# A change to a kernel

A Trainium2 kernel in Tile. Each change is traced through the code before it is run; then its result is given, and at the end why.

## The inputs

From the reference program:

~~~python
D_MODEL = 1024
BATCH = 1
SEQ = 512
DEPTH = 2
GRID_W = 64
CTX_LEN = 256
CHUNK = 128
A_GROUPS = 4
A_W = D_MODEL // 2
A_GROUP_DIM = A_W // A_GROUPS
B_HEAD_DIM = 64
B_W = D_MODEL // 2
B_HEADS = B_W // B_HEAD_DIM
WIN_H = 8
WIN_W = 16
MIX_IN = 2 * A_W + 3 * B_W
MIX_OUT = A_W + B_W
CONV_K = 31
CONV_W = D_MODEL
FFN = 4 * D_MODEL
N_EVEN = (DEPTH + 1) // 2
N_ODD = DEPTH // 2
EPS = 1e-6
NEG = -1e30
kernel_name = "hybrid_gmlp_natten_conformer_dit"
_drawn_inputs = setup_inputs
def setup_inputs(seed: int = 0) -> dict:
    key = jax.random.key(seed)
    ks = jax.random.split(key, 24)
    f32 = jnp.float32
    nrm = lambda k, shape, s: jax.random.normal(k, shape, f32) * s
    D = D_MODEL
    return {
        "x": nrm(ks[0], (BATCH, SEQ, D), 1.0),
        "c": nrm(ks[1], (BATCH, D), 1.0),
        "ctx": nrm(ks[2], (BATCH, CTX_LEN, D), 1.0),
        "c_ctx": nrm(ks[3], (D,), 1.0),
        "w_mod": nrm(ks[4], (DEPTH, D, 6 * D), 0.5 * D ** -0.5),
        "b_mod": nrm(ks[5], (DEPTH, 6 * D), 0.02),
        "norm_g": 1.0 + nrm(ks[6], (DEPTH, 2, D), 0.05),
        "w_in": nrm(ks[7], (N_EVEN, D, MIX_IN), D ** -0.5),
        "w_out": nrm(ks[8], (N_EVEN, MIX_OUT, D), MIX_OUT ** -0.5),
        "ln_v_g": 1.0 + nrm(ks[9], (N_EVEN, A_W), 0.05),
        "w_sp": nrm(ks[10], (N_EVEN, A_GROUPS, CHUNK, CHUNK), CHUNK ** -0.5),
        "b_sp": 1.0 + nrm(ks[11], (N_EVEN, A_GROUPS, CHUNK), 0.1),
        "rpb": nrm(ks[12], (N_EVEN, B_HEADS, 2 * WIN_H - 1, 2 * WIN_W - 1), 0.1),
        "w_pw1": nrm(ks[13], (N_ODD, D, 2 * CONV_W), D ** -0.5),
        "b_pw1": nrm(ks[14], (N_ODD, 2 * CONV_W), 0.02),
        "w_dw": nrm(ks[15], (N_ODD, CONV_K, CONV_W), CONV_K ** -0.5),
        "b_dw": nrm(ks[16], (N_ODD, CONV_W), 0.02),
        "ln_c_g": 1.0 + nrm(ks[17], (N_ODD, CONV_W), 0.05),
        "ln_c_b": nrm(ks[18], (N_ODD, CONV_W), 0.02),
        "w_pw2": nrm(ks[19], (N_ODD, CONV_W, D), CONV_W ** -0.5),
        "b_pw2": nrm(ks[20], (N_ODD, D), 0.02),
        "w_ff1": nrm(ks[21], (DEPTH, D, FFN), D ** -0.5),
        "w_ff2": nrm(ks[22], (DEPTH, FFN, D), FFN ** -0.5),
        "final_g": 1.0 + nrm(ks[23], (D,), 0.05),
    }
def setup_inputs(seed=0):
    import zlib
    import numpy as np
    out = dict(_drawn_inputs(seed))
    spreads = {}
    factors = {'ctx': 129.424,
     'ln_v_g': 7.194,
     'b_sp': 3.472,
     'rpb': 52.464,
     'b_pw1': 8.0,
     'b_dw': 8.0,
     'ln_c_g': 6.062,
     'ln_c_b': 28.23,
     'b_pw2': 8.0,
     'c_ctx': 8.0}
    for name, (base, spread) in spreads.items():
        noise = np.random.default_rng([zlib.crc32(name.encode()), seed]).standard_normal(out[name].shape)
        drawn = base * np.exp(spread * noise) if base else spread * noise
        out[name] = __import__('jax').numpy.asarray(drawn.astype(out[name].dtype))
    for name, factor in factors.items():
        out[name] = (out[name] * factor).astype(out[name].dtype)
    return out
~~~

## The kernel

This version passes the check below.

~~~python
import math
from collections import deque
from contextlib import ExitStack
import numpy as np
import concourse.bass as bass
import concourse.tile as tile
from concourse import mybir
from concourse._compat import with_exitstack
F32 = mybir.dt.float32
F32R = mybir.dt.float32r
AF = mybir.ActivationFunctionType
ALU = mybir.AluOpType
AX = mybir.AxisListType
P = 128
D = 1024
KC = D // P
T = 512
TC = 256
H = T // 2
EPS = 1e-6
NEG = -1e30
CONV_K = 31
PAD = CONV_K // 2
VECTOR_CONV = (1, 2, 3)
V_BMOD = 0
V_NG = V_BMOD + 96
V_FG = V_NG + 32
V_LNV = V_FG + 8
V_BPW1 = V_LNV + 4
V_WDW = V_BPW1 + 16
V_BDW = V_WDW + 8 * CONV_K
V_LCG = V_BDW + 8
V_LCB = V_LCG + 8
V_BPW2 = V_LCB + 8
NV = V_BPW2 + 8
C_ID = 0
C_ANTI = C_ID + P
C_HEAD = C_ANTI + P
C_TAP = C_HEAD + 2
C_MASK = C_TAP + 32
NC_ = C_MASK + 3 * 256
KSTART = [0, 8, 24, 32]
KKIND = [0, 1, 1, 2]
SHIFT = [0, -8, -8, -16]
@with_exitstack
def body(ctx: ExitStack, tc: tile.TileContext, I: dict, out: bass.AP):
    nc = tc.nc
    act, dve, pool, pe, sync = nc.scalar, nc.vector, nc.gpsimd, nc.tensor, nc.sync
    ctx.enter_context(tc.manual_schedule())
    cp = ctx.enter_context(tc.tile_pool(name="consts", bufs=1))
    wp = ctx.enter_context(tc.tile_pool(name="weights", bufs=1))
    bp = ctx.enter_context(tc.tile_pool(name="blocks", bufs=1))
    pp = ctx.enter_context(tc.tile_pool(name="psum", bufs=8, space=bass.MemoryType.PSUM))
    uid = [0]
    def nm(s):
        uid[0] += 1
        return f"{s}_{uid[0]}"
    def bank():
        return pp.tile([P, 512], F32, tag="ps", name=nm("ps"))
    def blk(dt=F32, s="b"):
        return bp.tile([P, 512], dt, tag="blk", name=nm(s), bufs=18)
    def slot(dt=F32, cols=512, s="t"):
        return bp.tile([P, cols], dt, tag="tmp", name=nm(s), bufs=6)
    def small(cols=8, s="sm"):
        return bp.tile([P, cols], F32, tag="small", name=nm(s), bufs=24)
    FULL = [(0, T)]
    HALVES = [(0, H), (H, T)]
    def mm3(ps, w, a, first, last):
        pe.matmul(ps, w[0], a[0], start=first, stop=False)
        pe.matmul(ps, w[1], a[0], start=False, stop=False)
        pe.matmul(ps, w[0], a[1], start=False, stop=last)
    def split(hi, lo, src, e=None, el=None):
        (e or act.copy)(hi, src)
        (el or dve).tensor_tensor(lo, src, hi.bitcast(F32), op=ALU.subtract)
    class Pieces:
        def __init__(self, parts):
            self.parts = parts
        def __getitem__(self, at):
            _, k, c = at
            return self.parts[k // 2][:, k % 2, c]
    class Weights:
        def __init__(self, srcs):
            self.srcs = srcs
            self.raws, self.his, self.extra = {}, {}, {}
            self.loaded = self.cut = self.used = self.freed = 0
        def load(self):
            n = self.loaded
            if n >= len(self.srcs):
                return
            self.loaded += 1
            t = wp.tile([P, KC, 256], F32, tag="raw", name=nm("raw"), bufs=2)
            sync.dma_start(t, self.srcs[n].rearrange("p (k c) -> p k c", c=256))
            self.raws[n] = t
        def pieces(self, n=1, el=None):
            for _ in range(n):
                i, q = divmod(self.cut, 4)
                held = sum(t not in self.extra for t in range(self.freed, i))
                if i >= self.loaded or (held > 1 and i not in self.extra):
                    return
                if q == 0:
                    if i in self.extra:
                        parts = self.extra[i]()
                    else:
                        hl = [wp.tile([P, KC, 256], F32R, tag=t, name=nm(t), bufs=2) for t in ("whi", "wlo")]
                        parts = [[t[:, 2 * j : 2 * j + 2, :] for j in range(4)] for t in hl]
                    self.his[i] = tuple(Pieces(t) for t in parts)
                hi, lo = self.his[i]
                e = (dve, pool)[q % 2] if el == "both" else el
                split(hi.parts[q], lo.parts[q], self.raws[i][:, 2 * q : 2 * q + 2, :], el=e)
                self.cut += 1
                if q == 3:
                    del self.raws[i]
                    self.load()
        def use(self):
            i = self.used
            self.used += 1
            while self.cut < 4 * (i + 1):
                before = self.cut
                self.pieces()
                assert self.cut > before
            return self.his.pop(i)
        def free(self):
            self.freed += 1
    ff_srcs = []
    for l in range(2):
        s = [I["w_ff1"][l, i] for i in range(4)]
        for g in range(1, 4):
            f1 = [I["w_ff1"][l, 4 * g + i] for i in range(4)]
            f2 = [I["w_ff2"][l, g - 1, i] for i in range(4)]
            s += [f1[0]] + (f2 + f1[1:] if g < 3 else f2[:3] + f1[1:] + f2[3:])
        ff_srcs.append(s + [I["w_ff2"][l, 3, i] for i in range(4)])
    w_in = I["w_in"]
    W = Weights([w_in[i] for i in (4, 5, 8, 9, 6, 7, 2, 3, 0, 1)] + [I["w_out"][i] for i in range(4)]
                + ff_srcs[0] + [I["w_pw1"][i] for i in range(8)] + [I["w_pw2"][i] for i in range(4)]
                + ff_srcs[1])
    aux = deque()
    def work(us):
        while aux and us > 0:
            queue = aux[0]
            cost, go = queue.popleft()
            go()
            us -= cost
            if not queue:
                aux.popleft()
            elif len(aux) > 1:
                aux[0], aux[1] = aux[1], aux[0]
    def steps(m, w, c, acts, evac, t0=0, t1=T, ks=range(KC), every=2):
        ks = list(ks)
        ps = bank()[:, : t1 - t0]
        for n, k in enumerate(ks):
            mm3(ps, (w[0][:, k, c : c + P], w[1][:, k, c : c + P]),
                (acts[k][0][:, t0:t1], acts[k][1][:, t0:t1]), n == 0, n == len(ks) - 1)
            if n % every == every - 1 and n < len(ks) - 1:
                yield
        evac(m, ps, t0, t1)
        yield
    def run(gen):
        for _ in gen:
            pass
    def together(ms, acts, evac, t0=0, t1=T, ks=range(KC), hook=None):
        ks = list(ks)
        pss = [bank()[:, : t1 - t0] for _ in ms]
        for n, k in enumerate(ks):
            a = acts[k][0][:, t0:t1], acts[k][1][:, t0:t1]
            for (m, w, c), ps in zip(ms, pss):
                pe.matmul(ps, w[0][:, k, c : c + P], a[0], start=n == 0, stop=False)
                pe.matmul(ps, w[1][:, k, c : c + P], a[0], start=False, stop=False)
            for (m, w, c), ps in zip(ms, pss):
                pe.matmul(ps, w[0][:, k, c : c + P], a[1], start=False, stop=n == len(ks) - 1)
            if hook:
                hook(n)
        return [lambda m=m, ps=ps: evac(m, ps, t0, t1) for (m, w, c), ps in zip(ms, pss)]
    def chunk(m, w, c, acts, evac, us, ks=range(KC), t0=0, t1=T, np_=2, el=None):
        ks = list(ks)
        ps = bank()[:, : t1 - t0]
        for n, k in enumerate(ks):
            mm3(ps, (w[0][:, k, c : c + P], w[1][:, k, c : c + P]),
                (acts[k][0][:, t0:t1], acts[k][1][:, t0:t1]), n == 0, n == len(ks) - 1)
        W.pieces(np_, el)
        work(us)
        evac(m, ps, t0, t1)
    ma = ExitStack()
    mpa = ma.enter_context(tc.tile_pool(name="mixer_a", bufs=1))
    def aslot(dt=F32, s="a"):
        return mpa.tile([P, 512], dt, tag="ablk", name=nm(s), bufs=12)
    cc = slot(cols=KC * 32, s="cc").rearrange("p (k m) -> p k m", m=32)
    sync.dma_start(cc, I["cc"])
    x0 = []
    for k in range(KC):
        t = aslot(s="x0")
        x0.append(t)
        sync.dma_start(t, I["xT"][:, k, :])
    st = ExitStack()
    sp = st.enter_context(tc.tile_pool(name="start", bufs=1))
    wmA = []
    def graw():
        return wp.tile([P, 2048], F32, tag="graw", name=nm("graw"), bufs=1)
    def load_wmA(i):
        w = graw() if i == 0 else sp.tile([P, 2048], F32, name=f"wmA{i}")
        sync.dma_start(w, I["wmA"][i])
        wmA.append(w.rearrange("p (k n) -> p k n", k=2))
    vec = cp.tile([P, NV], F32, name="vec")
    sync.dma_start(vec, I["vec"])
    kon = cp.tile([P, NC_], F32, name="kon")
    sync.dma_start(kon[:, :C_MASK], I["kon"][:, :C_MASK])
    for i in range(4):
        load_wmA(i)
    W.load()
    W.load()
    for i in range(4, 8):
        load_wmA(i)
    sync.dma_start(kon[:, C_MASK:], I["kon"][:, C_MASK:])
    ctile = []
    for k in range(0, KC, 2):
        t = aslot(s="ctx")
        sync.dma_start(t.rearrange("p (a b) -> p a b", b=TC), I["ctxT"][:, k : k + 2, :])
        ctile += [t[:, :TC], t[:, TC:]]
    ident = kon[:, C_ID : C_ID + P]
    anti = kon[:, C_ANTI : C_ANTI + P]
    ones = cp.tile([P, P], F32, name="ones")
    pool.memset(ones, 1.0)
    epsc = cp.tile([P, 1], F32, name="epsc")
    pool.memset(epsc, EPS)
    expo = cp.tile([P, 2], F32, name="expo")
    pool.memset(expo, -0.5)
    eps4 = cp.tile([P, 1], F32, name="eps4")
    pool.memset(eps4, 4 * EPS)
    def vcol(base, i, n=1):
        return vec[:, base + i : base + i + n]
    def preload(func):
        act.activation(small(1, "pre"), epsc, func)
    mods = {}
    class SumSq:
        def __init__(self, e=None):
            self.acc = self.late = None
            self.e = e or dve
        def add(self, src, t0, t1):
            if self.acc is None:
                self.acc = blk(s="acc")
                self.done = 0
            if self.done < t1:
                assert self.done == t0
                self.done = t1
                act.activation(self.acc[:, t0:t1], src, AF.Square)
                return
            sq = slot(cols=t1 - t0, s="sq")
            act.activation(sq, src, AF.Square)
            self.flush()
            self.late = sq, t0, t1
        def flush(self):
            if self.late:
                sq, t0, t1 = self.late
                self.e.tensor_tensor(self.acc[:, t0:t1], self.acc[:, t0:t1], sq, op=ALU.add)
                self.late = None
        def total(self, t0, t1):
            self.flush()
            self.ps = bank()[:, : t1 - t0]
            pe.matmul(self.ps, ones, self.acc[:, t0:t1], start=True, stop=True)
        def rstd(self, t0, t1):
            r = slot(cols=t1 - t0, s="rstd")
            act.activation(r, self.ps, AF.Sqrt, bias=epsc, scale=1.0 / D)
            dve.reciprocal(r, r)
            return r
    def gain(norm, s):
        t = small(8, "gs")
        dve.scalar_tensor_tensor(t, s, 1.0, vcol(V_NG, norm * 8, 8), op0=ALU.add, op1=ALU.mult)
        return t
    def modulate(items, r, alt):
        low = None
        for k, (src, gs, sh, hi, lo) in enumerate(items):
            t = slot(cols=src.shape[-1], s="t")
            dve.scalar_tensor_tensor(t, src, gs, r, op0=ALU.mult, op1=ALU.mult)
            if alt(k):
                act.activation(t, t, AF.Identity, bias=sh)
                act.copy(hi, t)
            else:
                act.activation(hi, t, AF.Identity, bias=sh)
            if low:
                low()
            def low(t=t, sh=sh, hi=hi, lo=lo, k=k):
                if alt(k):
                    pool.tensor_tensor(lo, t, hi.bitcast(F32), op=ALU.subtract)
                else:
                    dve.scalar_tensor_tensor(lo, t, sh, hi.bitcast(F32), op0=ALU.add, op1=ALU.subtract)
            yield
        low()
        yield
    def pair(s="h"):
        return blk(F32R, s + "hi"), blk(F32R, s + "lo")
    sc = blk(s="sc")[:, : KC * 32].rearrange("p (k m) -> p k m", m=32)
    act.activation(sc, cc, AF.Silu)
    ss = SumSq()
    for k in range(KC):
        ss.add(x0[k], 0, T)
    ss.total(0, T)
    r0 = ss.rstd(0, T)
    modA, gsA = [], []
    pmod = {}
    def mod_products(f, k0, k1):
        if k0 == 0:
            pmod[f] = bank()[:, :256]
        for k in range(k0, k1):
            for g in range(4):
                pe.matmul(pmod[f][32 * g : 32 * g + 32, :], sc[:, k, :],
                          wmA[4 * f + k // 2][:, k % 2, g * 256 : (g + 1) * 256],
                          start=k == 0, stop=k == KC - 1)
    def mod_columns(f):
        pm = pmod[f]
        ms = slot(cols=256, s="ms")
        act.copy(ms, pm)
        pmt = bank()[:, :256]
        for j in range(2):
            pe.transpose(pmt[:, j * P : (j + 1) * P], ms[:, j * P : (j + 1) * P], ident)
        m = cp.tile([P, 2, 2, 4], F32, name=f"modA{f}")
        gs = cp.tile([P, 2, 4], F32, name=f"gsA{f}")
        bm = vcol(V_BMOD, 0, 16).rearrange("p (s f g j) -> p f s g j", s=2, f=2, g=2)[:, f]
        for v in range(2):
            dve.tensor_tensor(
                m[:, v].rearrange("p s (g j) -> p s g j", g=2),
                pmt.rearrange("p (j s g m) -> p m s g j", j=2, s=2, g=2)[:, v], bm, op=ALU.add)
            dve.scalar_tensor_tensor(gs[:, v, :], m[:, v, 1, :], 1.0, vcol(V_NG, 4 * f, 4),
                                     op0=ALU.add, op1=ALU.mult)
        modA.append(m)
        gsA.append(gs)
    def colA(v, k):
        f, j = divmod(k, 4)
        return gsA[f][:, v, j : j + 1], modA[f][:, v, 0, j : j + 1]
    h = [pair() for _ in range(KC)]
    q0 = [bank() for _ in range(4)]
    def first_products(k0, k1):
        for k in range(k0, k1):
            for n in range(4):
                w, c = wqk[n // 2], (n % 2) * P
                mm3(q0[n], (w[0][:, k, c : c + P], w[1][:, k, c : c + P]), h[k], k == 0, k == KC - 1)
    def first_operand(f):
        return modulate([(x0[k], *colA(0, k), h[k][0], h[k][1]) for k in range(4 * f, 4 * f + 4)], r0,
                        lambda k: False)
    mod_products(0, 0, 8)
    mod_columns(0)
    mod = first_operand(0)
    next(mod)
    W.pieces(1)
    next(mod)
    W.pieces(4)
    run(mod)
    W.pieces(3)
    wqk = {0: W.use(), 1: W.use()}
    first_products(0, 3)
    mod_products(1, 0, 6)
    first_products(3, 4)
    mod_products(1, 6, 8)
    cs = SumSq(pool)
    for k in range(KC):
        cs.add(ctile[k], 0, TC)
    mod_columns(1)
    mod = first_operand(1)
    next(mod)
    cB = cp.tile([P, D], F32, name="cB")
    for i in range(2):
        pb = bank()
        for k in range(4):
            dgc = slot(cols=P, s="dgc")
            pool.tensor_scalar(dgc, ident, sc[:, 4 * i + k, 0:1], None, op0=ALU.mult)
            pe.matmul(pb[:, k * P : (k + 1) * P], ones, dgc, start=True, stop=True)
        act.copy(cB[:, i * 512 : (i + 1) * 512], pb)
    run(mod)
    st.close()
    first_products(4, 5)
    cs.total(0, TC)
    rc = cs.rstd(0, TC)
    first_products(5, 8)
    gemv_srcs = [(0, 2), (0, 3), (0, 4), (0, 5)] + [(1, q) for q in range(6)]
    for l, q in gemv_srcs:
        mods[(l, q)] = cp.tile([P, 8], F32, name=f"mod{l}{q}")
    gemv_tile = {}
    gpool = [None, 1]
    gs_ = ExitStack()
    def gemv_load(i):
        if i < 40:
            if gpool[0] and i % 2:
                t = gpool[0].tile([P, 2048], F32, tag="graw2", name=nm("graw2"), bufs=1)
            else:
                t = graw()
            sync.dma_start(t, I["wmB"][i])
            gemv_tile[i] = t
    def gemv(j):
        i, e = divmod(j, 2)
        l, q = gemv_srcs[j // 8]
        wv = gemv_tile[i][:, e * D : (e + 1) * D]
        dve.tensor_tensor_reduce(
            out=wv, in0=wv, in1=cB, scale=1.0, scalar=vcol(V_BMOD, l * 48 + q * 8 + j % 8),
            op0=ALU.mult, op1=ALU.add, accum_out=mods[(l, q)][:, j % 8 : j % 8 + 1])
        if e:
            del gemv_tile[i]
            while gpool[1] < (i + 3 if gpool[0] else i + 2):
                gemv_load(gpool[1])
                gpool[1] += 1
    def queue_gemv(j0, j1):
        jobs = [(1.2, lambda j=j: gemv(j)) for j in range(j0, j1)]
        if aux:
            aux[0].extend(jobs)
        else:
            aux.append(deque(jobs))
    mix = ExitStack()
    mp = mix.enter_context(tc.tile_pool(name="mixer", bufs=1))
    def mslot(dt=F32, s="m"):
        return mp.tile([P, 512], dt, tag="mblk", name=nm(s), bufs=14)
    def perm(t):
        return t.rearrange("p (b r c) -> p r b c", b=8, r=8)
    def tok(t):
        return t.rearrange("p (r b c) -> p r b c", b=8, r=8)
    q_s, k_s, kc_s, v_s = {}, {}, {}, {}
    def evac_qk(m, ps, t0, t1):
        kind, p_ = m
        if kind == "q":
            for e in range(2):
                t = slot(s="qt")
                act.activation(perm(t), tok(ps), AF.Copy, scale=kon[:, C_HEAD + e : C_HEAD + e + 1])
                pr = (aslot(F32R, "qh"), aslot(F32R, "ql"))
                split(pr[0], pr[1], t, dve.tensor_copy)
                q_s[2 * p_ + e] = pr
        else:
            t = slot(s="kt")
            act.copy(perm(t), tok(ps))
            pr = (mslot(F32R, "kh"), mslot(F32R, "kl"))
            split(pr[0], pr[1], t, dve.tensor_copy)
            k_s[p_] = pr
    hc = []
    for k in range(KC):
        t = mslot(F32R, "hc")
        hc.append((t[:, :TC], t[:, TC:]))
    run(modulate([(ctile[k], *colA(1, k), hc[k][0], hc[k][1]) for k in range(KC)], rc, lambda k: k % 2 == 1))
    preload(AF.Exp)
    for n in range(4):
        evac_qk(("qk"[n % 2], n // 2), q0[n], 0, T)
    def ctx_k(p_, w, c):
        ps = bank()[:, :TC]
        for k in range(KC):
            mm3(ps, (w[0][:, k, c : c + P], w[1][:, k, c : c + P]), hc[k], k == 0, k == KC - 1)
            if k == 3:
                yield
        t = mslot(F32R, "kc")
        act.copy(t[:, :TC], ps)
        dve.tensor_tensor(t[:, TC:], ps, t[:, :TC].bitcast(F32), op=ALU.subtract)
        kc_s[p_] = (t[:, :TC], t[:, TC:])
        yield
    def turn_v(m, t):
        v = mp.tile([P, 7, P], F32, tag="vtok", name=nm("vtok"), bufs=2)
        pa, pb = bank(), bank()
        for i in range(4):
            pe.transpose(pa[:, i * P : (i + 1) * P], t[:, i * P : (i + 1) * P], ident)
        for i in range(3):
            pe.transpose(pb[:, i * P : (i + 1) * P], t[:, i * P + 64 : (i + 1) * P + 64], ident)
        act.copy(v[:, 0:4, :].rearrange("p a b -> p (a b)"), pa)
        act.copy(v[:, 4:7, :].rearrange("p a b -> p (a b)"), pb[:, : 3 * P])
        v_s[m] = v
    later = deque()
    def evac_v(m, ps, t0, t1):
        t = aslot(s="vt")
        act.copy(perm(t), tok(ps))
        later.append(lambda: turn_v(m, t))
    def do_later():
        while later:
            later.popleft()()
    vc = [mp.tile([P, 512], F32, tag="vc", name=f"vc{i}", bufs=2) for i in range(2)]
    def ctx_v(i, w, n):
        ps = bank()[:, :256]
        for k in range(KC):
            hh, hl = hc[k][0][:, n * P : (n + 1) * P], hc[k][1][:, n * P : (n + 1) * P]
            pe.matmul(ps, hh, w[0][:, k, :], start=k == 0, stop=False)
            pe.matmul(ps, hl, w[0][:, k, :], start=False, stop=False)
            pe.matmul(ps, hh, w[1][:, k, :], start=False, stop=k == KC - 1)
            if k == 3:
                yield
        act.copy(vc[n][:, i * 256 : (i + 1) * 256], ps)
        yield
    def values(i):
        w = W.use()
        for e in range(2):
            yield from steps(2 * i + e, w, e * P, h, evac_v)
        yield from ctx_v(i, w, 0)
        if i == 0:
            do_later()
        yield from ctx_v(i, w, 1)
        W.free()
    def project(p_):
        w = W.use()
        yield from steps(("q", p_), w, 0, h, evac_qk)
        yield from steps(("k", p_), w, P, h, evac_qk)
        yield from ctx_k(p_, w, P)
        W.free()
    biases = mp.tile([P, 13, 256], F32, name="biases")
    pool.memset(biases[:, 12, :], 0.0)
    def load_bias(hd):
        rev = mp.tile([P, 272], F32, tag="rev", name=nm("rev"), bufs=2)
        src = I["rpb"]
        for b in range(2):
            sync.dma_start(
                rev[64 * b : 64 * b + 64, :265],
                bass.AP(src.tensor, src.offset + hd * 465 + 8 * b, [[31, 8], [1, 8], [1, 265]]))
        return rev
    def head_bias(hd, rev):
        ps = bank()
        pe.matmul(ps[:, :265], anti, rev[:, :265], start=True, stop=True)
        bt = biases[:, 3 * (hd % 4) : 3 * (hd % 4) + 3, :]
        for kind, sh in enumerate((0, -8, -16)):
            for b in range(2):
                o = 16 + sh + 16 * b
                dve.tensor_tensor(
                    bt[:, kind, 128 * b : 128 * b + 128].rearrange("p (b r c) -> p b r c", r=8, c=8),
                    ps[:, o : o + 248].rearrange("p (r w) -> p r w", w=31)[:, :, :16].rearrange(
                        "p r (b c) -> p b r c", c=8),
                    kon[:, C_MASK + kind * 256 + 128 * b : C_MASK + kind * 256 + 128 * b + 128].rearrange(
                        "p (b r c) -> p b r c", r=8, c=8),
                    op=ALU.add)
    gmv = mp.tile([P, 4, 4, 2], F32, name="gmv")
    gn, u_s = {}, {}
    def gelu2(dst, ps, n):
        t = slot(cols=n, s="gelu")
        act.activation(t, ps, AF.Square, scale=math.sqrt(0.044715))
        dve.scalar_tensor_tensor(t, t, 1.0, ps, op0=ALU.add, op1=ALU.mult)
        act.activation(t, t, AF.Tanh, scale=math.sqrt(2.0 / math.pi))
        dve.scalar_tensor_tensor(dst, t, 1.0, ps, op0=ALU.add, op1=ALU.mult)
    def gate(i):
        w = W.use()
        for n in range(4):
            ps = bank()[:, :256]
            for k in range(KC):
                hh, hl = h[k][0][:, n * P : (n + 1) * P], h[k][1][:, n * P : (n + 1) * P]
                pe.matmul(ps, hh, w[0][:, k, :], start=k == 0, stop=False)
                pe.matmul(ps, hl, w[0][:, k, :], start=False, stop=False)
                pe.matmul(ps, hh, w[1][:, k, :], start=False, stop=k == KC - 1)
                if k == 3:
                    yield
            if i == 0:
                gn[n] = mslot(s="gn")
            gt = gn[n][:, i * 256 : (i + 1) * 256]
            gelu2(gt, ps, 256)
            for e in range(2):
                bs = small(6, "bs")
                dve.bn_stats(bs, gt[:, e * P : (e + 1) * P])
                dve.bn_aggr(gmv[:, n, 2 * i + e, :], bs)
            yield
        W.free()
    def gate_norm():
        sd = mp.tile([P, 16], F32, name="gsd")
        act.activation(sd, gmv[:, :, :, 1].rearrange("p a b -> p (a b)"), AF.Sqrt, bias=eps4)
        dve.reciprocal(sd, sd)
        for n in range(4):
            for g in range(4):
                dve.tensor_scalar(gn[n][:, g * P : (g + 1) * P], gn[n][:, g * P : (g + 1) * P],
                                  gmv[:, n, g, 0:1], sd[:, 4 * n + g : 4 * n + g + 1],
                                  op0=ALU.subtract, op1=ALU.mult)
    def evac_u(m, ps, t0, t1):
        u_s[m] = mslot(s="u")
        gelu2(u_s[m], ps, T)
    def content(i):
        w = W.use()
        for e in range(2):
            yield from steps(2 * i + e, w, e * P, h, evac_u)
        W.free()
    units = [(p_, j) for p_ in range(4) for j in range(4)]
    sm, pts, po, yb, tot = {}, {}, {}, {}, {}
    def scores(u):
        p_, j = units[u]
        b0 = KSTART[j] // 8
        if j == 0:
            tot[p_] = mp.tile([P, 8], F32, tag="tot", name=nm("tot"), bufs=2)
        kk = tuple(k_s[p_][i][:, b0 * 64 : b0 * 64 + 256] for i in range(2))
        pss = []
        for e in range(2):
            hd = 2 * p_ + e
            ps = bank()
            qh = tuple(q_s[hd][i][:, j * P : (j + 1) * P] for i in range(2))
            mm3(ps[:, :256], qh, kk, True, True)
            mm3(ps[:, 256:], qh, kc_s[p_], True, True)
            pss.append(ps)
        res = []
        for e in range(2):
            hd = 2 * p_ + e
            s = mp.tile([P, 512], F32, tag="s", name=nm("s"), bufs=4)
            t = small(4, "st")
            kind = 3 * (hd % 4) + KKIND[j]
            dve.tensor_tensor_reduce(
                out=s.rearrange("p (a b) -> p a b", b=256), in0=pss[e].rearrange("p (a b) -> p a b", b=256),
                in1=biases[:, kind : 13 : 12 - kind, :], scale=-1.0, scalar=3e38,
                op0=ALU.add, op1=ALU.min, accum_out=t[:, 0:1])
            act.activation(s, s, AF.Exp, bias=t[:, 0:1], scale=-1.0, accum_out=tot[p_][:, 4 * e + j : 4 * e + j + 1])
            res.append(s)
        sm[u] = res
    def turn(u):
        pts[u] = []
        p_, j = units[u]
        if j == 3:
            dve.reciprocal(tot[p_], tot[p_])
        for e in range(2):
            s = sm[u][e]
            pt = bank()
            for i in range(4):
                pe.transpose(pt[:, i * P : (i + 1) * P], s[:, i * P : (i + 1) * P], ident)
            t = mp.tile([P, 512], F32, tag="pt", name=nm("pt"), bufs=2)
            (dve.tensor_copy if e else act.copy)(t, pt)
            pts[u].append(t)
        del sm[u]
    def weigh(u):
        p_, j = units[u]
        if j == 0:
            po[p_] = bank()
        b0 = KSTART[j] // 8
        i0 = b0 // 2 if b0 % 2 == 0 else 4 + b0 // 2
        for i in range(4):
            for e in range(2):
                hd = 2 * p_ + e
                lv = v_s[p_][:, i0 + i, e * 64 : e * 64 + 64] if i < 2 else vc[i - 2][:, hd * 64 : hd * 64 + 64]
                pe.matmul(po[p_][e * 64 : e * 64 + 64, j * P : (j + 1) * P], lv,
                          pts[u][e][:, i * P : (i + 1) * P], start=i == 0, stop=i == 3)
        del pts[u]
        if j == 3:
            pr = bank()
            for i in range(4):
                for e in range(2):
                    pe.matmul(pr[64 * e : 64 * e + 64, i * P : (i + 1) * P],
                              tot[p_][:, 4 * e + i : 4 * e + i + 1].to_broadcast([P, 64]), ident,
                              start=True, stop=True)
            rs = slot(s="rs")
            act.copy(rs, pr)
            b = aslot(s="yb")
            dve.tensor_tensor(tok(b), perm(po[p_]), perm(rs), op=ALU.mult)
            yb[p_] = b
    revs = {hd: load_bias(hd) for hd in range(2)}
    gemv_load(0)
    queue_gemv(0, 24)
    run(ctx_k(0, wqk[0], P))
    W.free()
    W.pieces(4)
    run(ctx_k(1, wqk[1], P))
    W.free()
    for n, _ in enumerate(values(0)):
        if n in (2, 4):
            head_bias(n // 2 - 1, revs.pop(n // 2 - 1))
        W.pieces(1)
        if n % 3 == 2:
            work(1)
    gate_in = {}
    def filling():
        yield from values(1)
        yield from project(2)
        yield from project(3)
        for name, s in (("bsp", I["b_sp"].partition_broadcast(P)), ("wsp", I["w_spT"])):
            gate_in[name] = mslot(s=name).rearrange("p (g q) -> p g q", q=P)
            sync.dma_start(gate_in[name], s)
        yield from gate(0)
        yield from gate(1)
        yield from content(0)
        yield from content(1)
    fill = filling()
    nfill = [0]
    def more(n):
        for _ in range(n):
            if next(fill, 1) is None:
                nfill[0] += 1
            W.pieces(1)
    NU = len(units)
    for u in range(NU):
        scores(u)
        more(1)
        if u >= 2:
            weigh(u - 2)
        more(1)
        p_, j = units[u]
        if u >= 1:
            turn(u - 1)
        if p_ < 3 and j in (0, 1):
            revs[2 * p_ + 2 + j] = load_bias(2 * p_ + 2 + j)
        if p_ < 3 and j in (1, 2):
            head_bias(2 * p_ + 1 + j, revs.pop(2 * p_ + 1 + j))
        more(1)
        work(1)
        if u in (7, 11):
            later.popleft()()
        if u >= 8:
            more(1)
    weigh(NU - 2)
    turn(NU - 1)
    more(2)
    weigh(NU - 1)
    gate_norm()
    more(100)
    y = {}
    for p_ in range(4):
        y[4 + p_] = pair(s="y")
        split(y[4 + p_][0], y[4 + p_][1], yb[p_])
    for g in range(4):
        ps = bank()
        for n in range(4):
            pe.matmul(ps[:, n * P : (n + 1) * P], gn[n][:, g * P : (g + 1) * P], gate_in["wsp"][:, g, :],
                      start=True, stop=True)
        s = slot(s="sg")
        dve.scalar_tensor_tensor(
            s.rearrange("p (n q) -> p n q", q=P), ps.rearrange("p (n q) -> p n q", q=P),
            vcol(V_LNV, g), gate_in["bsp"][:, g : g + 1, :].to_broadcast([P, 4, P]), op0=ALU.mult, op1=ALU.add)
        dve.scalar_tensor_tensor(s, s, 0.5, u_s[g], op0=ALU.mult, op1=ALU.mult)
        y[g] = pair(s="y")
        split(y[g][0], y[g][1], s)
    mix.close()
    ma.close()
    xp = ctx.enter_context(tc.tile_pool(name="stream", bufs=1))
    x = xp.tile([P, KC, T], F32, name="x")
    for i in range(2):
        sync.dma_start(x[:, 4 * i : 4 * i + 4, :], I["xT"][:, 4 * i : 4 * i + 4, :])
    def residual(gate, ss):
        def evac(m, ps, t0, t1):
            dve.scalar_tensor_tensor(x[:, m, t0:t1], ps, gate[:, m : m + 1], x[:, m, t0:t1],
                                     op0=ALU.mult, op1=ALU.add)
            if ss is not None:
                ss.add(x[:, m, t0:t1], t0, t1)
        return evac
    def norm_between(acts, evac, ss, norm, l, qs, qc, evac_next, ids, third, ks=range(KC),
                     between=lambda: None):
        (a0, a1), (b0, b1) = HALVES
        gs = gain(norm, mods[(l, qc)])
        sh = mods[(l, qs)]
        hs = [pair() for _ in range(KC)]
        w = W.use()
        def halves(t0, t1, r):
            return modulate([(x[:, k, t0:t1], gs[:, k : k + 1], sh[:, k : k + 1],
                              hs[k][0][:, t0:t1], hs[k][1][:, t0:t1]) for k in range(KC)], r,
                            lambda k: k % 2 == 1)
        def go(gen, n=1):
            for _ in range(n):
                next(gen, None)
        W.extra[W.used + 1] = third
        chunk(6, w, 0, acts, evac, 0, ks, a0, a1, 3, "both")
        seven = together([(7, w, P)], acts, evac, a0, a1, ks)[0]
        seven()
        W.pieces(1, pool)
        box = {}
        def hook(n):
            if n == 4:
                ss.total(a0, a1)
                box["a"] = halves(a0, a1, ss.rstd(a0, a1))
        six = together([(6, w, 0)], acts, evac, b0, b1, ks, hook)[0]
        ma_ = box["a"]
        six()
        go(ma_, 2)
        seven = together([(7, w, P)], acts, evac, b0, b1, ks)[0]
        W.free()
        go(ma_, 2)
        seven()
        between()
        go(ma_)
        v0 = W.use()
        v1 = W.use()
        four = [(m, v, c) for m, v, c in zip(ids, (v0, v0, v1, v1), (0, P, 0, P))]
        def hook(n):
            if n == 2:
                ss.total(b0, b1)
                box["b"] = halves(b0, b1, ss.rstd(b0, b1))
            go(ma_)
            if n > 3:
                go(box["b"])
        ea = together(four, hs, evac_next, a0, a1, hook=hook)
        def hook(n):
            if n < 4:
                ea[n]()
            go(box["b"])
            if n > 3:
                W.pieces(1, "both")
        eb = together(four, hs, evac_next, b0, b1, hook=hook)
        W.free()
        W.free()
        for e in eb:
            e()
            W.pieces(1)
        return hs
    preload(AF.Sqrt)
    ss = SumSq()
    order = [4, 5, 6, 7, 0, 1, 2, 3]
    res = residual(mods[(0, 2)], ss)
    w0, w1 = W.use(), W.use()
    evs = together([(0, w0, 0), (1, w0, P), (2, w1, 0), (3, w1, P)], y, res, ks=order)
    W.free()
    W.free()
    for e in evs:
        e()
    w = W.use()
    for i in range(2):
        chunk(4 + i, w, i * P, y, res, 2, order)
    W.free()
    def mlp(l, lead, us, tail):
        ff = ExitStack()
        if not l:
            gpool[0] = gs_.enter_context(tc.tile_pool(name="graw2", bufs=1))
        fp = ff.enter_context(tc.tile_pool(name=f"hidden{l}", bufs=1))
        ss = SumSq()
        hid = {}
        def evac1(m, ps, t0, t1):
            if m not in hid:
                hid[m] = tuple(fp.tile([P, T], F32R, tag="hid", name=nm("hid"), bufs=32) for _ in range(2))
            hi, lo = hid[m][0][:, t0:t1], hid[m][1][:, t0:t1]
            z = slot(cols=t1 - t0, s="z")
            act.activation(z, ps, AF.Relu)
            dve.tensor_tensor(z, z, z, op=ALU.mult)
            split(hi, lo, z)
        def third():
            ts = [[fp.tile([P, T], F32R, tag="hid", name=nm("w3"), bufs=32) for _ in range(2)] for _ in range(4)]
            return [[t[e].rearrange("p (k c) -> p k c", c=256) for t in ts] for e in range(2)]
        h = lead(evac1, [(0, i) for i in range(4)], third)
        def ff1(g, i):
            w = W.use()
            for e in range(2):
                chunk((g, 2 * i + e), w, e * P, h, evac1, us)
            W.free()
        def ff2(g, i):
            acts = [hid[(g, k)] for k in range(KC)]
            w = W.use()
            ev = residual(mods[(l, 5)], ss if g == 3 else None)
            for e in range(2):
                chunk(2 * i + e, w, e * P, acts, ev, us)
            W.free()
        ff1(0, 2)
        ff1(0, 3)
        for g in range(1, 4):
            ff1(g, 0)
            n2 = 4 if g < 3 else 3
            for i in range(n2):
                ff2(g - 1, i)
            for i in range(1, 4):
                ff1(g, i)
            for i in range(n2, 4):
                ff2(g - 1, i)
        for i in range(3):
            ff2(3, i)
        r = tail([hid[(3, k)] for k in range(KC)], residual(mods[(l, 5)], ss), ss, ff, third)
        return r
    queue_gemv(24, 80)
    TP = T + 2 * PAD + 1
    cv = {}
    def conv_begin():
        conv = ExitStack()
        vp = conv.enter_context(tc.tile_pool(name="conv", bufs=1))
        cv["stack"], cv["vp"] = conv, vp
        wq = vp.tile([P, KC, 32], F32, name="wq")
        sync.dma_start(wq, I["w_taps"])
        cv["wq"] = wq
        cv["matrices"] = {}
        cv["y"], cv["g"], cv["y4"] = {}, {}, {}
        preload(AF.Sigmoid)
    def evac_glu(m, ps, t0, t1):
        kind, c = m
        if kind == "g":
            sg = slot(cols=t1 - t0, s="sg")
            act.activation(sg, ps, AF.Sigmoid, bias=vcol(V_BPW1, 8 + c))
            cv["g"][c, t0] = sg
            return
        vp = cv["vp"]
        if c not in cv["y"]:
            yt = vp.tile([P, TP], F32, tag="ypad", name=nm("ypad"), bufs=6)
            pool.memset(yt[:, :PAD], 0.0)
            pool.memset(yt[:, PAD + T :], 0.0)
            cv["y"][c] = yt
        yt = cv["y"][c]
        dve.scalar_tensor_tensor(yt[:, PAD + t0 : PAD + t1], ps, vcol(V_BPW1, c), cv["g"].pop((c, t0)),
                                 op0=ALU.add, op1=ALU.mult)
        if t1 < T:
            return
        z = vp.tile([P, T], F32, name=nm("zc"), tag="zc", bufs=8)
        zs[c] = z
        if c in VECTOR_CONV:
            def tap(k):
                if k == 0:
                    dve.tensor_scalar(z, yt[:, 0:T], vcol(V_WDW, c * CONV_K), vcol(V_BDW, c),
                                      op0=ALU.mult, op1=ALU.add)
                else:
                    dve.scalar_tensor_tensor(z, yt[:, k : k + T], vcol(V_WDW, c * CONV_K + k), z,
                                             op0=ALU.mult, op1=ALU.add)
            jobs = [(0.7, lambda k=k: tap(k)) for k in range(CONV_K)]
            aux.append(deque(jobs + [(1.8, lambda: take(c, dve))]))
        else:
            for g in range(4):
                y4 = vp.tile([P, T + 28], F32, tag="y4", name=nm("y4"), bufs=12)
                for u in range(4):
                    to, of = y4[32 * u : 32 * u + 32], yt[32 * g : 32 * g + 32, u : u + T + 28]
                    if c == 7 and g == 3:
                        act.copy(to, of)
                    else:
                        sync.dma_start(to, of)
                cv["y4"][c, g] = y4
    zs = {}
    def conv_weights(c):
        n = len(cv["matrices"]) % 2
        wd = cv["matrices"][c] = cv["wd"][:, n * 1024 : n * 1024 + 1024].rearrange("p (a b) -> p a b", b=32)
        pool.tensor_tensor(
            wd, kon[:, C_TAP : C_TAP + 32].unsqueeze(1).to_broadcast([P, 32, 32]),
            cv["wq"][:, c].unsqueeze(2).to_broadcast([P, 32, 32]), op=ALU.mult)
    def conv_steps(c, t0, t1):
        wd = cv["matrices"][c]
        ps = bank()[:, : t1 - t0]
        for k in range(8):
            if k == 3:
                yield
            for g in range(4):
                pe.matmul(ps[32 * g : 32 * g + 32, :], wd[:, g * 8 + k, :],
                          cv["y4"][c, g][:, 4 * k + t0 : 4 * k + t1], start=k == 0, stop=k == 7)
        act.activation(zs[c][:, t0:t1], ps, AF.Identity, bias=vcol(V_BDW, c))
        yield
    def conv_pe(c, t0=0, t1=T):
        run(conv_steps(c, t0, t1))
    def colsum(ps, t):
        pe.matmul(ps, ones, t, start=True, stop=True)
    def take(c, e, t0=0, t1=T):
        m0 = cv["m0"]
        lsum, lsq = cv["sums", e is pool]
        z = zs[c][:, t0:t1]
        e.tensor_tensor(z, z, m0[:, t0:t1], op=ALU.subtract)
        if (e is pool) not in cv["begun"]:
            cv["begun"].add(e is pool)
            e.tensor_copy(lsum[:, t0:t1], z)
            act.activation(lsq[:, t0:t1], z, AF.Square)
        else:
            sq = slot(cols=t1 - t0, s="sq")
            act.activation(sq, z, AF.Square)
            e.tensor_tensor(lsum[:, t0:t1], lsum[:, t0:t1], z, op=ALU.add)
            e.tensor_tensor(lsq[:, t0:t1], lsq[:, t0:t1], sq, op=ALU.add)
    def conv_module(h):
        vp = cv["vp"]
        cv["sums", False] = tuple(vp.tile([P, T], F32, name=nm("lsum")) for _ in range(2))
        cv["sums", True] = cB[:, :T], cB[:, T:]
        cv["begun"] = set()
        (a0, a1), (b0, b1) = HALVES
        def glu(c):
            w = W.use()
            chunk(("g", c), w, 0, h, evac_glu, 4.0, el=pool)
            chunk(("a", c), w, P, h, evac_glu, 4.0, el=pool)
            W.free()
        bg = small(8, "bg")
        dve.tensor_tensor(bg, vcol(V_BPW2, 0, 8), mods[(1, 2)], op=ALU.mult)
        cv["wd"] = graw()
        conv_weights(0)
        conv_weights(4)
        def biased(ms):
            for m in ms:
                act.activation(x[:, m, :], x[:, m, :], AF.Identity, bias=bg[:, m : m + 1])
        glu(2)
        biased((0, 1))
        glu(3)
        conv_pe(0)
        biased((2, 3))
        work(6)
        glu(4)
        cv["m0"] = vp.tile([P, T], F32, name="m0")
        ps = bank()
        colsum(ps, zs[0])
        act.activation(cv["m0"], ps, AF.Copy, scale=1.0 / 128.0)
        take(0, pool)
        glu(5)
        biased((4, 5))
        glu(6)
        conv_pe(4)
        conv_weights(5)
        conv_weights(6)
        biased((6, 7))
        work(6)
        take(4, pool)
        glu(7)
        preload(AF.Silu)
        conv_pe(5)
        conv_weights(7)
        W.pieces(4, pool)
        conv_pe(6, a0, a1)
        work(100)
        take(5, dve)
        for i in range(2):
            dve.tensor_tensor(cv["sums", False][i], cv["sums", False][i], cv["sums", True][i], op=ALU.add)
        lsum, lsq = cv["sums", False]
        ch = [pair(s="ch") for _ in range(KC)]
        stat = {}
        def sums(t0, t1):
            ps = bank()[:, :4]
            for i in range(4):
                b = t0 + i % 2 * P
                pe.matmul(ps[:, i : i + 1], (lsum, lsq)[i // 2][:, b : b + P], ones[:, :1], start=True, stop=True)
            q = small(8, "q")
            dve.tensor_scalar(q[:, 0:4], ps, 1.0 / D, None, op0=ALU.mult)
            dve.tensor_tensor(q[:, 4:6], q[:, 0:2], q[:, 0:2], op=ALU.mult)
            dve.scalar_tensor_tensor(q[:, 4:6], q[:, 2:4], EPS, q[:, 4:6], op0=ALU.add, op1=ALU.subtract)
            pool.tensor_tensor(q[:, 2:4], q[:, 4:6], expo, op=ALU.pow)
            stat[t0] = q
        def stats(t0, t1):
            q = stat[t0]
            ps = bank()
            for i in range(4):
                pe.matmul(ps[:, i * P : (i + 1) * P], q[:, i : i + 1].to_broadcast([P, P]), ident,
                          start=True, stop=True)
            r = vp.tile([P, T], F32, tag="mur", name=nm("mur"), bufs=2)
            act.copy(r[:, :H], ps[:, :H])
            act.copy(r[:, H:], ps[:, H:])
            stat[t0] = r
        def normed(t0, t1):
            mu, r = stat[t0][:, :H], stat[t0][:, H:]
            for i in range(KC + 2):
                if i < KC:
                    z = zs[i][:, t0:t1]
                    (pool if i % 2 else dve).tensor_tensor(z, z, mu, op=ALU.subtract)
                if 0 < i < KC + 1:
                    z = zs[i - 1][:, t0:t1]
                    dve.tensor_tensor(z, z, r, op=ALU.mult)
                if i > 1:
                    k = i - 2
                    split(ch[k][0][:, t0:t1], ch[k][1][:, t0:t1], zs[k][:, t0:t1], el=pool if k % 2 else dve)
                if 0 < i < KC + 1:
                    act.activation(z, z, AF.Silu, scale=vcol(V_LCG, i - 1), bias=vcol(V_LCB, i - 1))
                yield
        def go(gen, n=1):
            for _ in range(n):
                next(gen, None)
        take(6, dve, a0, a1)
        conv_pe(7, a0, a1)
        take(7, dve, a0, a1)
        conv_pe(6, b0, b1)
        sums(a0, a1)
        last = conv_steps(7, b0, b1)
        next(last)
        stats(a0, a1)
        na = normed(a0, a1)
        go(na)
        next(last)
        go(na, 2)
        take(6, dve, b0, b1)
        go(na)
        take(7, dve, b0, b1)
        ss = SumSq()
        g1 = mods[(1, 2)]
        evac = residual(g1, ss)
        w0, w1 = W.use(), W.use()
        def hook(n):
            go(na)
            if n == 2:
                sums(b0, b1)
            if n == 4:
                stats(b0, b1)
                cv["nb"] = normed(b0, b1)
            if n > 4:
                go(cv["nb"])
        four = [(0, w0, 0), (1, w0, P), (2, w1, 0), (3, w1, P)]
        evA = together(four, ch, evac, a0, a1, hook=hook)
        nb = cv["nb"]
        for k in range(4):
            evA[k]()
            go(nb)
        go(nb, 9)
        preload(AF.Sqrt)
        evB = together(four, ch, evac, b0, b1, hook=lambda n: W.pieces(1) if n > 5 else None)
        W.free()
        W.free()
        W.pieces(2)
        for e in evB:
            e()
        w = W.use()
        for i in range(2):
            chunk(4 + i, w, i * P, ch, evac, 0)
        W.free()
        cv["stack"].close()
        gs_.close()
        return ch, evac, ss
    def lead0(evac, ids, third):
        return norm_between(y, res, ss, 1, 0, 3, 4, evac, ids, third, order)
    def tail0(acts, ev, ss, ff, third):
        while aux:
            work(1)
        def free_gemv():
            ts = [wp.tile([P, 2048], F32R, tag="graw", name=nm("w3"), bufs=1),
                  gpool[0].tile([P, 2048], F32R, tag="graw2", name=nm("w3"), bufs=1)]
            return [[t[:, 512 * q : 512 * q + 512].rearrange("p (k c) -> p k c", c=256) for q in range(4)]
                    for t in ts]
        def between():
            ff.close()
            conv_begin()
        return norm_between(acts, ev, ss, 2, 1, 0, 1, evac_glu, [("g", 0), ("a", 0), ("g", 1), ("a", 1)],
                            free_gemv, between=between)
    h = mlp(0, lead0, 1.2, tail0)
    ch, ev, ssc = conv_module(h)
    def lead1(evac, ids, third):
        return norm_between(ch, ev, ssc, 3, 1, 3, 4, evac, ids, third)
    def tail1(acts, ev, ss, ff, third):
        w = W.use()
        for t0, t1 in HALVES:
            evs = together([(6, w, 0), (7, w, P)], acts, ev, t0, t1)
            for e in evs:
                e()
            ss.total(t0, t1)
            r = ss.rstd(t0, t1)
            o = wp.tile([P, KC, H], F32, tag="raw", name=nm("o"), bufs=2)
            for k in range(KC):
                dve.scalar_tensor_tensor(o[:, k, :], x[:, k, t0:t1], vcol(V_FG, k), r, op0=ALU.mult, op1=ALU.mult)
                if k % 4 == 3:
                    sync.dma_start(out[:, k - 3 : k + 1, t0:t1], o[:, k - 3 : k + 1, :])
        ff.close()
    mlp(1, lead1, 0, tail1)
def _layout(inp):
    g = {k: np.asarray(v) for k, v in inp.items()}
    f = np.float32
    def cols(v):
        return v.reshape(-1, P).T
    def wt(w):
        k, n = w.shape
        return w.reshape(k // P, P, n // 256, 256).transpose(2, 1, 0, 3).reshape(n // 256, P, (k // P) * 256)
    a = {}
    a["xT"] = g["x"][0].reshape(T, KC, P).transpose(2, 1, 0)
    a["ctxT"] = g["ctx"][0].reshape(TC, KC, P).transpose(2, 1, 0)
    cc = np.zeros((P, KC, 32), f)
    cc[:, :, 0] = cols(g["c"][0])
    cc[:, :, 1] = cols(g["c_ctx"])
    a["cc"] = cc
    wm = g["w_mod"]
    a["wmA"] = wm[0][:, :2048].reshape(4, 2, P, 2, 2, 512).transpose(4, 0, 2, 1, 3, 5).reshape(8, P, 2048)
    rest = np.concatenate([wm[0][:, 2048:].T, wm[1].T], 0)
    a["wmB"] = rest.reshape(40, 2, P, D).transpose(0, 2, 1, 3).reshape(40, P, 2 * D)
    vec = [cols(g["b_mod"]), cols(g["norm_g"]), cols(g["final_g"]), cols(g["ln_v_g"]), cols(g["b_pw1"]),
           g["w_dw"][0].reshape(CONV_K, KC, P).transpose(2, 1, 0).reshape(P, KC * CONV_K),
           cols(g["b_dw"]), cols(g["ln_c_g"]), cols(g["ln_c_b"]), cols(g["b_pw2"])]
    a["vec"] = np.concatenate(vec, 1)
    kon = np.zeros((P, NC_), f)
    kon[:, C_ID : C_ID + P] = np.eye(P)
    kon[:, C_ANTI : C_ANTI + P] = np.eye(P)[::-1]
    c = (np.arange(P) // 64) * 8 + np.arange(P) % 8
    for kind, sh in enumerate((0, -8, -16)):
        key = np.arange(256)
        wrel = sh + (key // 64) * 8 + key % 8
        lo = c - 8
        if kind == 0:
            lo = np.maximum(lo, 0)
        if kind == 2:
            lo = np.minimum(lo, 0)
        ok = (wrel[None, :] >= lo[:, None]) & (wrel[None, :] < lo[:, None] + 16)
        kon[:, C_MASK + kind * 256 : C_MASK + (kind + 1) * 256] = np.where(ok, 0.0, NEG)
    kon[:64, C_HEAD] = 0.125
    kon[64:, C_HEAD + 1] = 0.125
    kon[:, C_TAP : C_TAP + 32] = np.tile(np.eye(32), (4, 1))
    a["kon"] = kon
    wd = np.pad(g["w_dw"][0], ((0, 1), (0, 0))).reshape(8, 4, KC, 4, 32)
    a["w_taps"] = wd.transpose(1, 4, 2, 3, 0).reshape(P, KC, 32)
    w = g["w_in"][0]
    qk = [np.concatenate([w[:, 1024 + i * P : 1024 + (i + 1) * P], w[:, 1536 + i * P : 1536 + (i + 1) * P]], 1)
          for i in range(4)]
    a["w_in"] = wt(np.concatenate([w[:, :1024]] + qk + [w[:, 2048:]], 1))
    a["w_out"] = wt(g["w_out"][0])
    w = g["w_pw1"][0]
    a["w_pw1"] = wt(w.reshape(D, 2, KC, P)[:, ::-1].transpose(0, 2, 1, 3).reshape(D, 2 * D))
    a["w_pw2"] = wt(g["w_pw2"][0])
    a["w_ff1"] = np.stack([wt(g["w_ff1"][l]) for l in range(2)])
    a["w_ff2"] = np.stack([np.stack([wt(g["w_ff2"][l][D * i : D * (i + 1)]) for i in range(4)]) for l in range(2)])
    a["w_spT"] = g["w_sp"][0].transpose(2, 0, 1)
    a["b_sp"] = g["b_sp"][0]
    a["rpb"] = np.pad(g["rpb"][0].reshape(-1), 16)
    return {k: np.ascontiguousarray(v) for k, v in a.items()}
def kernel(**inputs):
    import concourse.bacc as _bacc
    from concourse.bass_utils import run_bass_kernel_spmd as _run
    nc = _bacc.Bacc("TRN2", target_bir_lowering=False, num_devices=1)
    arrays, args = {}, {}
    for name, a in _layout(inputs).items():
        arrays[f"in_{name}_dram"] = a
        args[name] = nc.dram_tensor(f"in_{name}_dram", a.shape, mybir.dt.from_np(a.dtype), kind="ExternalInput").ap()
    out = nc.dram_tensor("out_0_dram", (P, KC, T), F32, kind="ExternalOutput").ap()
    with tile.TileContext(nc) as tc:
        body(tc, args, out)
    r = _run(nc, [arrays], core_ids=[0])
    got = r.results[0]["out_0_dram"]
    return np.ascontiguousarray(got.reshape(P, KC, T).transpose(2, 1, 0).reshape(1, T, D))
~~~

## The check

Each version is built for the chip and then run in the instruction-level simulator with its race detector on. The run must end, and the outputs must be finite and agree with the reference within bounds. A version can fail by a data race, a semaphore race, a deadlock, NaN or inf, wrong values, a read of memory that it has not written, or a refusal by the build. The simulator fills memory that was never written with NaN and refuses most reads of bytes that still belong to an earlier tile. Tile gives a tile its slot at its first write; tiles of one tag take their slots in the order in which the code first writes them, while other ready work may be reordered; a deadlock over slots is found when the kernel is built. The race detector takes semaphore waits and drains, with what follows from them, as order. Queue order serves between TensorE's matmuls and transposes, except in the row-tile case below; on another engine it does not order a compute instruction's write after an earlier compute instruction's read, whatever the distance. It also counts as data races, when nothing orders them, two engines on one PSUM bank and 32-partition quadrant, reads included; two matmuls from different row tiles of one tiling mode into one bank and quadrant; and two Pool instructions in which different Q7 cores both read or both write the same 16 partitions, the cores being counted from each operand's start partition. A wait on an engine's compute instruction covers its earlier compute instructions. Most reads of SBUF or PSUM bytes last written under another tensor's name are refused, padding included.

## Change 1, to the kernel above

~~~diff
--- before.py
+++ after.py
@@ -718,9 +718,14 @@
     def norm_between(acts, evac, ss, norm, l, qs, qc, evac_next, ids, third, ks=range(KC),
                      between=lambda: None):
         (a0, a1), (b0, b1) = HALVES
+        hs = [pair() for _ in range(KC)]
+        W.extra[W.used + 2] = third
+        w = W.use()
+        for i in range(2):
+            chunk(4 + i, w, i * P, acts, evac, 2, ks, np_=4, el="both")
+        W.free()
         gs = gain(norm, mods[(l, qc)])
         sh = mods[(l, qs)]
-        hs = [pair() for _ in range(KC)]
         w = W.use()
         def halves(t0, t1, r):
             return modulate([(x[:, k, t0:t1], gs[:, k : k + 1], sh[:, k : k + 1],
@@ -729,7 +734,6 @@
         def go(gen, n=1):
             for _ in range(n):
                 next(gen, None)
-        W.extra[W.used + 1] = third
         chunk(6, w, 0, acts, evac, 0, ks, a0, a1, 3, "both")
         seven = together([(7, w, P)], acts, evac, a0, a1, ks)[0]
         seven()
@@ -783,10 +787,6 @@
     W.free()
     for e in evs:
         e()
-    w = W.use()
-    for i in range(2):
-        chunk(4 + i, w, i * P, y, res, 2, order)
-    W.free()
     def mlp(l, lead, us, tail):
         ff = ExitStack()
         if not l:
@@ -829,7 +829,7 @@
                 ff1(g, i)
             for i in range(n2, 4):
                 ff2(g - 1, i)
-        for i in range(3):
+        for i in range(2):
             ff2(3, i)
         r = tail([hid[(3, k)] for k in range(KC)], residual(mods[(l, 5)], ss), ss, ff, third)
         return r
@@ -1056,10 +1056,6 @@
         W.pieces(2)
         for e in evB:
             e()
-        w = W.use()
-        for i in range(2):
-            chunk(4 + i, w, i * P, ch, evac, 0)
-        W.free()
         cv["stack"].close()
         gs_.close()
         return ch, evac, ss
@@ -1083,6 +1079,10 @@
     def lead1(evac, ids, third):
         return norm_between(ch, ev, ssc, 3, 1, 3, 4, evac, ids, third)
     def tail1(acts, ev, ss, ff, third):
+        w = W.use()
+        for i in range(2):
+            chunk(4 + i, w, i * P, acts, ev, 0)
+        W.free()
         w = W.use()
         for t0, t1 in HALVES:
             evs = together([(6, w, 0), (7, w, P)], acts, ev, t0, t1)
~~~

### Trace

1. The hunks in order.
   - `norm_between` gains a prologue. It makes `hs`, sets `W.extra[W.used + 2] = third` and uses one weight. It then runs `chunk(4 + i, ..., 2, ks, np_=4, el="both")` twice and frees. Tags: `blk`, `whi`/`wlo`, `raw`, `ps`, `tmp`, `graw`, `graw2`, `hid`. `gain` and `sh` now follow it.
   - The old `W.extra[W.used + 1] = third` is gone.
   - The chunks for m=4,5 after the w_out `together` are gone.
   - The last `ff2(3, i)` loop runs 2 trips instead of 3.
   - `conv_module` loses its m=4,5 chunks before `cv["stack"].close()` and `gs_.close()`.
   - `tail1` gains m=4,5 chunks with us=0.

2. Is each column block still computed exactly once, with the right weight? The stream is w_in 0..9, w_out 10..13, layer-0 ff 14..45 (4+8+8+8+4=32), w_pw1 46..53, w_pw2 54..57, layer-1 ff 58..89. lead0 uses 12 for m=4,5 and 13 for m=6,7. tail0 uses 44 (`ff2(3, 2)`, so m=4,5) and 45. lead1 uses 56 and 57. tail1 uses 88 and 89. Each `norm_between` receives the same `acts`, `evac` and `ks` as the removed calls: `y, res, order`; hid of g=3; `ch, ev`. tail0 passes `residual(mods[(l, 5)], ss)` with the same `ss`. The count closes.

3. The key moved. Before, it was set after use of weight u (m=6,7), so `used + 1` was u+2, that is v1. Now used is u-1 at the setting, so the key is u+1, that is v0. Does `pieces` still progress? In lead0 used=freed=12 and the key is 14.
   - `use()` takes 12 and cuts up to 52.
   - Chunk m=4 cuts 13: held = {12} = 1, allowed.
   - Chunk m=5 cuts 14: held = {12, 13} = 2, but 14 is in `extra`, so it is allowed and `third()` runs. After 13 is cut, loaded is 16, so the raw exists.
   - `W.free()` makes freed 13. `chunk(6, ..., 3, "both")` cuts three pieces of 15: held counts 13 only. `W.pieces(1, pool)` ends 15.
   - `v0 = W.use()` and `v1 = W.use()` find both cut. The assertion cannot fire.

4. Do the two `whi` slots suffice? 12 and 13 occupy them. 15 takes the slot of 12, whose last readers are the chunk m=5 matmuls, already emitted. Those matmuls need no later ACT result. After 13 is freed, the hook cuts 16: range(14, 16) holds 15 alone, since 14 is extra. 16 takes 13's slot. No wait points forward.

5. Could the keyed weight have been started as an ordinary tile before the key exists? For tail0, cutting 46 with freed=44 at most would find 44 and 45 held, so it returns. For lead1, evB's hook sees 54 and 55 held and returns; after the frees `W.pieces(2)` cuts two pieces of 56. Key 58 is set before 58 is reached. For lead0, cutting stops before 12 until 10 and 11 are freed. All three close.

6. Where does `third` write, and is the memory free?
   - lead0, lead1: eight `hid` tiles from `fp`, opened before `lead`. They are the first of 32, as before, and are read to the end of `eb`. hid 0..3 add 8, the rest of g=0 adds 8 more; that is 24.
   - tail0: `free_gemv` takes `graw` and `graw2`. `while aux: work(1)` precedes it, so job 79 and every gemv read is emitted. `gemv_load` stops at 40. `cv["wd"] = graw()` comes only in `conv_module`, after `eb`'s last read of v0.
   - Shapes: a 512-column slice viewed 2 x 256 matches `raws[i][:, 2 * q : 2 * q + 2, :]`.
   - With `"both"`, odd pieces subtract on Pool. Both inputs and the output are SBUF tiles from partition 0; the Trainium skill's PSUM page bars Pool only from PSUM.

7. Removing the chunks before `queue_gemv(24, 80)` also removes their `work(2)`. Is `mods[(0, 4)]` complete when `gain` reads it? `values(0)` yields 4+4+2+2=12 times, so `n % 3 == 2` gives 4 jobs. The 16 units give 16 more. Twenty are done: 0..19. Columns of (0,3) are 8..15 and of (0,4) are 16..23, so 20..23 remain. `queue_gemv(24, 80)` extends the same deque, leaving 20..79 in order. Each prologue chunk with us=2 runs two jobs (2, 0.8, -0.4), so 20..23 are emitted before `gain`. The moved `gs` line is what makes this work. The suspicion of a read before write closes.

8. Those four jobs now run with `gpool[0]` set. After job 19 (i=9), `gpool[1]` is 11 and tile 10 sits in `graw`. Job 21: tile 10 is dropped, the bound is 13, 11 loads to `graw2` and 12 to `graw`. Job 23: bound 14, 13 goes to `graw2`, freed by 11. Job 25: bound 15, 14 goes to `graw`. Parity stays consistent, one live tile per slot. `mods[(0, 5)]` column m is job 24+m; the first ff2 evac comes after 7 jobs, so it is safe.

9. `hs` created earlier: slots come at first write, and `modulate` still writes after `ss.total(a0, a1)`. `y` takes 16 of 18 `blk` slots, acc one. hs[0] hi takes the last. hs[0] lo and hs[1] hi wait for operand releases by the m=7 b matmuls, which need only a bank and cut weight u. The added chunks finish before any `hs` write, so no new cycle.

10. The closing in `conv_module` now precedes m=4,5. Those chunks read `ch` (`blk` in `bp`), x, weights, and `g1` in `cp`; none is in a closed pool. zs and stat were last read by `normed` before. hidden1 covers that space, and its first w3 writes follow all those emitted reads. Pools close conv, then graw2, innermost first.

11. Sums of squares: the first `add` covers (0, T), so later full and half adds accumulate; `total` flushes. In tail1 the m=4,5 chunks precede the first `ss.total`, so both are counted. `W.pieces` there reaches no further than weight 89 and returns at the loaded limit. Work calls in tail0 and lead1 find `aux` empty: `while aux` leaves none in tail0, and conv's 3 x 23.5 us fit in its calls ending with `work(100)`.

12. PSUM: each chunk takes one of eight banks and evacuates it on DVE; no matmul tile position changes. No tag or buffer count grows, so no new space total arises.

13. Weighing: no fault was found. The riskiest accesses are the `gain` read of `mods[(0, 4)]`, closed by the two us=2 chunks and the moved `gs` line, and the early take of `graw`/`graw2`, closed by `while aux: work(1)`. The forecast is a pass.

Verdict before the run: it passes the check (chance of passing: 90 in 100).

### Result

The version passed the check.

## Why change 1 passed

A near version read memory that it had not written, or went out of bounds:

~~~text
RuntimeError: Attempt to read data for sbuf tensor mod04_484 (id: 101) accessed memory that's partially uninitialized
~~~

From that version to this one:

~~~diff
--- before.py
+++ after.py
@@ -719,12 +719,12 @@
                      between=lambda: None):
         (a0, a1), (b0, b1) = HALVES
-        gs = gain(norm, mods[(l, qc)])
-        sh = mods[(l, qs)]
         hs = [pair() for _ in range(KC)]
         W.extra[W.used + 2] = third
         w = W.use()
         for i in range(2):
-            chunk(4 + i, w, i * P, acts, evac, 0, ks, np_=4, el="both")
+            chunk(4 + i, w, i * P, acts, evac, 2, ks, np_=4, el="both")
         W.free()
+        gs = gain(norm, mods[(l, qc)])
+        sh = mods[(l, qs)]
         w = W.use()
         def halves(t0, t1, r):
~~~

The delicate place is `gain(norm, mods[(l, qc)])` in `lead0`, where `mods[(0, 4)]` must have all eight columns. In `gemv`, `gemv_srcs[j // 8]` makes those columns jobs 16 to 23. Before `lead0`, `values(0)` yields 12 times and runs `work(1)` at n = 2, 5, 8, 11: four jobs. The 16 units run one each, so jobs 0 to 19 are done.

The removed `chunk(4 + i, w, i * P, y, res, 2, order)` pair used to run the last four. The change moves them into `norm_between` with us=2: each `work(2)` goes 2, 0.8, -0.4, so it runs two jobs. Jobs 20 to 23 are emitted, and only then comes the moved `gs = gain(...)`.

The near version called `gain` first and passed us=0, so columns 4 to 7 were unwritten. Its message names `mod04_484` as "partially uninitialized". That the reader is the `scalar_tensor_tensor` in `gain` is likely, since the message does not name the instruction. Either half alone (us=2 with `gain` first, or us=0 with `gain` after) is not run; by the count both would leave the columns unwritten.

The rule, that most SBUF reads, this one among them, must find every byte written, comes from the check and the message. The shifted key is sound too: `W.used + 2`, set before the added `use()`, names v0, where the old key named v1.

On a chip. No chip run of this version is shown, and a pass in the simulator leaves that open.

The trace in hindsight. The forecast was right. Step 7 decided it: 20 jobs done, four left, two chunks of two jobs, then the moved `gain`. The near run confirms that risk.

Step 11 is false at "the first `add` covers (0, T)" for the sum made in `conv_module`. There `evA` adds (0, 256) first and `evB` adds (256, 512) later. It holds because `if self.done < t1` squares straight into each half in turn, with `assert self.done == t0` met; the later full-width adds for m=4,5 then find `done` at 512.

The pass settles, for the simulator only, the doubts in steps 3 to 6 and 9 about the earlier `third` call and slot waits, and in step 8 about the `graw`/`graw2` alternation.

To carry over. When matmul chunks that also drain a side queue are moved past a consumer of that queue, count the jobs emitted before the consumer's first read, column by column. Check that the moved calls keep their work budget and that the read stays behind them.
